# A change to a kernel

A Trainium2 kernel in raw Bass. Each change is traced through the code before it is run; then its result is given, and at the end why.

## The inputs

From the reference program:

~~~python
D_MODEL = 1024
BATCH = 1
SEQ = 1024
DEPTH = 1
DEC_BATCH = 1
DEC_SEQ = 64
PAST_LEN = 512
CHUNK = 64
Q_BLOCK = 128
N_MEM = 256
EPS = 1e-6
BRANCH_W = D_MODEL // 2
N_BRANCH = 3
SB_HEADS = 8
SB_DIM = BRANCH_W // SB_HEADS
SB_W = SB_HEADS * SB_DIM
GLA_HEADS = 4
GLA_DK = 64
GLA_DV = BRANCH_W // GLA_HEADS
GLA_K = GLA_HEADS * GLA_DK
GLA_V = GLA_HEADS * GLA_DV
GLA_RANK = 16
GLA_TAU = 16.0
MEM_HEADS = 4
MEM_DIM = BRANCH_W // MEM_HEADS
MEM_W = MEM_HEADS * MEM_DIM
SPLITS = (SB_W, SB_W, SB_W, GLA_K, GLA_K, GLA_V, GLA_RANK, GLA_V, MEM_W, N_BRANCH * D_MODEL)
IN_W = SB_W * 3 + GLA_K * 2 + GLA_V * 2 + GLA_RANK + MEM_W + N_BRANCH * D_MODEL
N_GROUPS = 4
EXPERTS_PER_GROUP = 8
N_EXPERTS = N_GROUPS * EXPERTS_PER_GROUP
TOP_K = 2
D_EXPERT = D_MODEL // 2
MOE_BLOCK = 128
kernel_name = 'hybrid_stream_sb_gla_hmoe_step'
~~~

The reference program's inputs, by name, type and shape:

~~~text
x_prompt: float32 [1, 1024, 1024]
x_sample: float32 [1, 64, 1024]
mem_prompt: float32 [1, 256, 1024]
cache_sb_k: float32 [1, 1, 512, 8, 64]
cache_sb_v: float32 [1, 1, 512, 8, 64]
state_gla: float32 [1, 1, 4, 64, 128]
cache_mem_k: float32 [1, 1, 256, 4, 128]
cache_mem_v: float32 [1, 1, 256, 4, 128]
norm_mix: float32 [1, 1024]
w_in: float32 [1, 1024, 6672]
w_gla_a2: float32 [1, 16, 256]
b_gla_a: float32 [1, 256]
gla_norm: float32 [1, 512]
norm_mem: float32 [1, 1024]
w_mem_kv: float32 [1, 1024, 1024]
w_branch: float32 [1, 3, 512, 1024]
w_out: float32 [1, 1024, 1024]
norm_ffn: float32 [1, 1024]
w_coarse: float32 [1, 1024, 4]
b_coarse: float32 [1, 4]
w_fine: float32 [1, 4, 1024, 8]
b_fine: float32 [1, 4, 8]
w_e_gate: float32 [1, 32, 1024, 512]
w_e_up: float32 [1, 32, 1024, 512]
w_e_down: float32 [1, 32, 512, 1024]
norm_final: float32 [1024]
~~~

## The kernel

This version passes the check below. Parts that the changes do not touch are left out, as marked.

~~~python
from contextlib import ExitStack
import concourse.bass as bass
from concourse import mybir
F32 = mybir.dt.float32
F32R = mybir.dt.float32r
BF16 = mybir.dt.bfloat16
I32 = mybir.dt.int32
U32 = mybir.dt.uint32
ACT = mybir.ActivationFunctionType
ALU = mybir.AluOpType
AX = mybir.AxisListType
P = 128
D = 1024
KC = D // P
SEQ, DEC = 1024, 64
T = SEQ + DEC
NT = 9
FULL = SEQ // P
GROUPS = [(0, 384), (384, 384), (768, 320)]
WIDE = [(0, 512), (512, 512), (1024, 64)]
PAST, NMEM, CH = 512, 256, 64
# ... lines 22 to 28 left out
NG, EPG, NE = 4, 8, 32
DE = 512
MAIN = 128
OVER = (2 * T) // (MAIN + 1)
SLOTS = (NE + OVER) * P
def rows_of(t):
    return P if t < FULL else DEC
# ... lines 36 to 50 left out
        last = nc.tensor.matmul(out, wh, xh, start=False, stop=(closes and i == len(parts) - 1))
    return last
def build(nc, io, stop_after=99):
# ... lines 54 to 59 left out
    ysd = nc.dram_tensor("expert_rows", (SLOTS, D), F32).ap()
    slot_tok = nc.dram_tensor("slot_token", (SLOTS + 2 * P, 1), I32).ap()
    uid = [0]
    def at(name, shape, dt, off):
        uid[0] += 1
        return nc.alloc_sbuf_tensor_at(f"{name}_{uid[0]}", shape, dt, offset=BASE + off)
    BASE = 16512
    TW = T * 4
    XH, XL = 0, KC * TW
    OS = 2 * KC * TW
    OG, OM = OS + 4 * TW, OS + 8 * TW
    RING = OS + 12 * TW
    CON = RING + 9 * 4096
# ... lines 73 to 79 left out
    ident = at("ident", [P, P], F32, CON)
# ... lines 81 to 87 left out
    def sems(ctx, prefix, names):
        return [ctx.semaphore(f"{prefix}_{n}") for n in names.split()]
# ... lines 90 to 162 left out
    with ExitStack() as own, Stage(nc) as ctx:
# ... lines 164 to 166 left out
        half = lambda t, i: t[:, 512 * i:512 * i + 512]
# ... lines 168 to 183 left out
        scored, sdone, scanned, tfilled, tcopied, used, ocopied, overlaid = sems(
# ... lines 185 to 271 left out
        def _(pool):
# ... lines 273 to 275 left out
            nc.gpsimd.affine_select(out=ident[:, :], in_=ident[:, :], compare_op=ALU.not_equal, fill=1.0,
                                    base=0, pattern=[[-1, P]], channel_multiplier=1)
            nc.gpsimd.affine_select(out=below[:, :], in_=ones[:, :], compare_op=ALU.is_gt, fill=0.0,
                                    base=0, pattern=[[-1, P]], channel_multiplier=1)
            nc.gpsimd.affine_select(out=above[:, :], in_=ones[:, :], compare_op=ALU.is_gt, fill=0.0,
                                    base=0, pattern=[[1, P]], channel_multiplier=-1)
# ... lines 282 to 300 left out
            nc.gpsimd.affine_select(out=over[:, T - DEC - P:T - DEC], in_=ones[:, :], compare_op=ALU.is_ge, fill=0.0,
                                    base=0, pattern=[[1, P]], channel_multiplier=-1)
# ... lines 303 to 784 left out
    G, E = [la, bs], [tt, qr]
    SM = CON + 2560
# ... lines 787 to 793 left out
    with ExitStack() as own, Stage(nc) as ctx:
        pj2, qk, ub, ob = [own.enter_context(nc.psum_tensor(n, [P, 1024], F32)) for n in ("gproj", "gpair", "gupd", "gout")]
        QB = [qk[:, 0:512], qk[:, 512:1024], ub[:, 0:512], ub[:, 512:1024], qk[:, 0:512]]
        TB, VB = ob[:, 0:512], [ob[:, 512:1024], qk[:, 512:1024], ub[:, 0:512]]
        half = lambda t, i: t[:, 512 * i:512 * i + 512]
# ... lines 799 to 806 left out
        row0, row1, mgain_in, msquared, mrooted, mnormed, mturned, mhigh, mlow, cache_in, scored, peaked, expd, scaled, \
            tturned, tcopied, outed, out_read, mstored = sems(
# ... lines 809 to 876 left out
        def _(pool):
# ... lines 878 to 889 left out
            pool.sem_inc(consts, 1)
        @block.tensor
        def _(pe):
# ... lines 893 to 916 left out
            def turn(p, kind, g):
# ... lines 918 to 920 left out
                else:
                    pe.wait_ge(drained, first["v", 2 * p + "ab".index(kind)] + g + 1)
# ... lines 923 to 935 left out
            def pair(p, t):
# ... lines 937 to 977 left out
            def squares(p, g):
# ... lines 979 to 982 left out
                last.then_inc(summed, 1)
# ... lines 984 to 1118 left out
        def _(act):
# ... lines 1120 to 1123 left out
            def drain(j):
                b, g = units[j]
                kind, i = BLOCKS[b]
                c0, n = (0, NMEM) if kind in ("mk", "mv") else GROUPS[g]
                act.wait_ge(projected, j + 1)
                scale = 1.0
                if kind == "q":
                    if i:
                        act.wait_ge(qd_ready, 1)
                    dst, scale = qr[:, c0:c0 + n], CH ** -0.5
                elif kind == "k":
                    if i:
                        act.wait_ge(turned, 3)
                    dst = ke[:, c0:c0 + n]
                elif kind == "v":
                    vi = 3 * i + g
                    if vi >= 4:
                        act.wait_ge(turned, [3, 12][(vi - 4) // 6] + (vi - 4) % 6 + 1)
                    dst = vT[vi % 4][:, 0:n]
                elif kind == "mq":
                    dst, scale = mqT[:, c0:c0 + n], P ** -0.5
                    act.wait_ge(mnormed, 2)
                elif kind in ("mk", "mv"):
                    dst = (mkT if kind == "mk" else mvT)[:, :]
                elif kind == "gate":
                    dst = sg[g][:, 0:n]
                else:
                    if i < 2:
                        act.wait_ge(qd_ready, 2)
                        act.wait_ge(ke_ready, 2)
                    else:
                        act.wait_ge(siled, i - 1)
                    dst = G[i % 2][:, c0:c0 + n]
                nc.scalar.activation(dst, half(pj2, j % 2)[:, 0:n], ACT.Copy, scale=scale).then_inc(drained, 1)
# ... lines 1158 to 1182 left out
            def root(p, g):
                c0, n = WIDE[g]
                act.wait_ge(summed, 3 * p + g + 1)
# ... lines 1186 to 1279 left out
        def _(ve):
# ... lines 1281 to 1314 left out
            def copy(p, kind, g):
# ... lines 1316 to 1321 left out
                dst, src = ken if kind == "k" else gvn, half(ub, e % 2)
# ... lines 1323 to 1334 left out
            def advance(p, t):
# ... lines 1336 to 1340 left out
                for u in range(rows_of(t) // CH):
                    c = 2 * t + u
                    src, dst = (c, c + 1) if c < 16 else (17, 18)
                    ve.drain()
                    nc.vector.scalar_tensor_tensor(out=S[:, dst, :], in0=S[:, src, :], scalar=dec[:, p, c:c + 1],
                                                   in1=half(ub, u)[:, 0:P], op0=ALU.mult, op1=ALU.add).then_inc(advanced, 1)
# ... lines 1347 to 1354 left out
            def silu(h):
# ... lines 1356 to 1361 left out
                ve.sem_inc(siled, 1)
# ... lines 1363 to 1487 left out
    banks = [top.enter_context(nc.psum_tensor(f"banks{i}", [P, 1024], F32)) for i in range(4)]
    PA, PB, TB, Z0, Z1, A0, A1, OB = [banks[i // 2][:, 512 * (i % 2):512 * (i % 2) + 512] for i in range(8)]
# ... lines 1490 to 1509 left out
    woh = [at("woh", [P, D], F32R, off + 4096 * k) for off in (OS + 16384, 0) for k in range(4)]
    tile_h = [at("tile_h", [P, KC, P], F32R, off) for off in (57344, RING + 16384)]
    tile_l = [at("tile_l", [P, KC, P], F32R, off) for off in (61440, RING + 20480)]
    xt = [at("xt", [P, D], F32, RING + 8192 + 4096 * i) for i in range(2)]
    gb = at("gb", [P, D], F32, RING + 24576)
    nrow = [at("nrow", [P, D], F32, o5 + 4096 * i) for i in range(2)]
    nT = at("nT", [P, KC, P], F32, o5 + 8192)
    hlast = at("hlast", [P, KC, P], F32, 65536)
    hrow = lambda n, rows: hlast[0:rows, :, :] if n == FULL else mixT[0:rows, :, n * P:n * P + P]
    wide = lambda ap: ap.rearrange("p (k c) -> p k c", c=P)
    wr = at("wr", [P, KC, NG + NE], F32, SM)
    br = at("br", [P, NG + NE], F32, SM + 1152)
    gcol = at("gcol", [P, KC], F32, SM + 1312)
# ... lines 1523 to 1529 stand in the diff
    partial = at("partial", [P, 1], F32, f + 448)
    assert f + 480 <= CON + 1024
    f = o5 + 12288
    oh = at("oh", [P, 2, NT, NE], F32, f)
    rk = at("rk", [P, NT, 2], F32, f + 2304)
    eid = at("eid", [P, NT, 2], F32, f + 2400)
    lgd = at("lgd", [P, NT, NG], F32, f + 2496)
    dif = at("dif", [P, NT], F32, f + 2656)
# ... lines 1538 to 1540 left out
    lgf = at("lgf", [P, NE], F32, f + 32)
    lgm = at("lgm", [P, NE], F32, f + 160)
# ... lines 1543 to 1545 left out
    pen = at("pen", [P, NG], F32, f + 448)
# ... lines 1547 to 1554 left out
    rms = at("rms", [P, NT], F32, f + 2208)
# ... lines 1556 to 1559 left out
    novi = at("novi", [P, NE], I32, f + 2912)
    pre = at("pre", [P, NE], F32, f + 3040)
    pair = at("pair", [P, NT, 2], F32, f + 3168)
    isov = at("isov", [P, NT, 2], F32, f + 3264)
    tot = at("tot", [P, NT], F32, f + 3360)
    zero32 = at("zero32", [P, NE], F32, f + 3424)
    cmp = at("cmp", [P, OVER, NE], F32, f + 3552)
    assert f + 3552 + 4 * OVER * NE <= CON
    which = [at("which", [P, 2, P], F32, OS + 49152 + 1024 * i) for i in range(2)]
    tokoh = [at("tokoh", [P, 2, NE], F32, OS + 51200 + 256 * i) for i in range(2)]
# ... lines 1570 to 1575 stand in the diff
    RAW, HI = 8, 6
    raw_at = [32768, 40960, 49152, 57344, 0, 8192, 16384, 24576]
    hig_at = [OS + 32768, OS + 40960, OS, OS + 8192, OS + 16384, OS + 24576]
    raw = [at("raw", [P, 2048], F32, off) for off in raw_at]
    low = [at("low", [P, 2048], F32R, off) for off in raw_at]
    hig = [at("hig", [P, 2048], F32R, off) for off in hig_at]
    def half_view(tile, q):
        return tile[:, :].rearrange("p (k n) -> p k n", k=2 if halves[q][0] == "d" else 4)
# ... lines 1584 to 1590 stand in the diff
    xel = [at("xel", [P, KC, P], F32R, e0 + 16384 + 4096 * i) for i in range(2)]
    hth = [at("hth", [P, 4, P], F32R, e0 + 24576 + 2048 * i) for i in range(2)]
    htl = [at("htl", [P, 4, P], F32R, e0 + 28672 + 2048 * i) for i in range(2)]
    assert e0 + 32768 <= f
    toks = at("toks", [P, NE], I32, f + 32)
    tcur = at("tcur", [P, 1], I32, f + 288)
    ye = [at("ye", [P, D], F32, o5 + 4096 * i) for i in range(2)]
# ... lines 1598 to 1600 left out
    wdx = at("wdx", [P, 4, D], F32, OS)
    xex = at("xex", [P, D], F32, OS + 16384)
    xtx = at("xtx", [P, KC, P], F32, OS + 20480)
# ... lines 1604 to 1613 stand in the diff
        q = place[kind, NE - 1, h]
        rows_at += [(raw_at[q % RAW] + 4096 * i, q + 1) for i in range(2)]
        if kind == "u":
# ... lines 1617 to 1630 stand in the diff
        g_in0, g_in1, b_in0, b_in1, g_high, g_low, b_high, b_low, o_high, o_low, projected, gated, branched, weighed, \
            merged, cleared = sems(ctx, "mx", "g_in0 g_in1 b_in0 b_in1 g_high g_low b_high b_low o_high o_low projected "
                                   "gated branched weighed merged cleared")
        wo_in = sems(ctx, "wo", "0 1 2 3 4 5 6 7")
        router_in, gain_in, wo_high, wo_low, x0, x1, thigh, tlow, mixed, hdone, sq_done, rooted, ndone, hturned, ncopied, \
            logged, picked, ranked, taken, placed, listed, filled, consts, kept0, kept1, expd, counted, found, again, halved, offset, gained, lastcopied, asked = sems(
                ctx, "rt", "router_in gain_in wo_high wo_low x0 x1 thigh tlow mixed hdone sq_done rooted ndone hturned ncopied "
                "logged picked ranked taken placed listed filled consts kept0 kept1 expd counted found again halved offset "
                "gained lastcopied asked")
        named, f0, f1, xturned, xhigh, xlow, used, high, lowed, silued, multiplied, gturned, hhigh, hlow, emptied, s0, s1, lefthalf, halfout, \
            *loaded = sems(ctx, "x", "named f0 f1 xturned xhigh xlow used high lowed silued multiplied gturned hhigh hlow "
                           "emptied s0 s1 lefthalf halfout " + " ".join(f"l{i}" for i in range(RAW)))
# ... lines 1643 to 1651 stand in the diff
        g_in, b_in, x_in, kept = [g_in0, g_in1], [b_in0, b_in1], [x0, x1], [kept0, kept1]
        fetched, stored = [f0, f1], [s0, s1]
        block = ctx.enter_context(nc.Block())
# ... lines 1655 to 1658 left out
        def further(eng, body):
            eng.wait_ge(found, 1)
            many = eng.value_load(ovi[0:1, OVER:OVER + 1], min_val=0, max_val=OVER)
            with eng.If(many > 0):
                if eng.engine == nc.gpsimd.engine:
                    for k in range(2):
                        for t in range(NT):
                            r = rows_of(t)
                            eng.indirect_dma_start(slot_tok, bass.IndirectOffsetOnAxis(ap=sidx[k][0:r, t:t + 1], axis=0),
                                                   tok[0:r, t:t + 1], None).then_inc(again, 16)
                    eng.wait_ge(again, 16 * 2 * NT)
                with eng.Fori(0, OVER // 2) as i:
                    for u in range(2):
                        with eng.If(many > i * 2 + u):
                            e = None
# ... lines 1674 to 1679 stand in the diff
                n, d = divmod(i, KC)
                if i > 2:
                    sp.wait_ge(projected, 3 * i - 6)
                c0 = C_GT + n * D + d * P
# ... lines 1684 to 1709 left out
            for q in range(3, len(halves)):
                if q >= RAW:
                    sp.wait_ge(used, q - RAW + 1)
                sp.dma_start(half_view(raw[q % RAW], q), half_src(q)).then_inc(loaded[q % RAW], 16)
            sp.wait_ge(used, len(halves))
            def body(b, e):
                sp.wait_ge(more_down, b + 1)
                sp.sem_inc(passed, 1)
                sp.dma_start(wgx[:, :, :], wgd[bass.ds(e, 1), :, :, :].rearrange("e p k n -> (e p) k n")).then_inc(more_g, 16)
                sp.dma_start(wux[:, :, :], wud[bass.ds(e, 1), :, :, :].rearrange("e p k n -> (e p) k n")).then_inc(more_u, 16)
                sp.dma_start(wdx[:, :, :], wdd[bass.ds(e, 1), :, :, :].rearrange("e p k n -> (e p) k n")).then_inc(more_d, 16)
            further(sp, body)
            sp.wait_ge(closed, 1)
            sp.dma_start(gf[:, :], io["norm_final"].partition_broadcast(P)).then_inc(norm_in, 16)
            for i, t in enumerate(TAIL[:-1]):
                r = rows_of(t)
                sp.wait_ge(finished, i + 1)
                sp.dma_start(yp[t * P:t * P + r, :] if t < FULL else ysm[:, :], yo[t][0:r, :]).then_inc(returned, 16)
            for half in range(2):
                t, c = TAIL[-1], slice(512 * half, 512 * half + 512)
                sp.wait_ge(finished, NT + half)
# ... lines 1731 to 1733 left out
        def _(pool):
            with nc.allow_non_contiguous_dma(reason="router weights, once"):
                pool.dma_start(wr[:, :, 0:NG], io["w_coarse"][0, :, :].rearrange("(k p) e -> p k e", p=P)).then_inc(router_in, 16)
# ... lines 1737 to 1740 left out
            pool.dma_start(br[:, 0:NG], io["b_coarse"][0, :].partition_broadcast(P)).then_inc(router_in, 16)
# ... lines 1742 to 1745 left out
            for b in range(OVER):
                pool.wait_ge(branched, 3 * b + 3)
                dst = ysd[b * P + NE * P:b * P + NE * P + P, :].rearrange("p (a c) -> p a c", c=256)
                pool.dma_start(dst, nil[:, :].unsqueeze(1).to_broadcast([P, D // 256, 256])).then_inc(cleared, 16)
            pool.wait_ge(cleared, 16 * OVER)
# ... lines 1751 to 1766 left out
            pool.sem_inc(consts, 1)
# ... lines 1768 to 1776 left out
            for n in range(NE):
                if n >= 2:
                    pool.wait_ge(xturned, 2 * n - 2)
                pool.indirect_dma_start(xe[n % 2][:, :], None, htd,
                                        bass.IndirectOffsetOnAxis(ap=toks[:, n:n + 1], axis=0)).then_inc(fetched[n % 2], 16)
                if n == 0:
                    pool.sem_inc(asked, 1)
            pool.wait_ge(xturned, 2 * NE)
            pool.wait_ge(found, 1)
# ... lines 1786 to 1798 stand in the diff
                pool.dma_start(tcur[:, :], slot_tok[bass.ds(b * P + NE * P, P), :]).then_inc(more_t, 16)
                pool.wait_ge(more_t, 16 * b + 16)
                pool.sem_inc(passed, 1)
# ... lines 1802 to 1817 stand in the diff
                u = i % 2
                if i > 1:
                    pe.wait_ge(g_low, i - 1)
                for g, (c0, m) in enumerate(GROUPS):
# ... lines 1822 to 1836 left out
            def project(n, half, k0, k1):
                u, rows = n % 2, rows_of(n)
# ... lines 1839 to 1847 left out
                for k in range(k0, k1):
                    if n == 0 and half == 0:
                        pe.wait_ge(wo_low, k + 1)
                    if n == FULL:
                        pair, out = tile_h[u][:, k, 0:2 * DEC], hbanks[u][half][:, :]
# ... lines 1853 to 1860 left out
            def turn(n, parts=(0, 1)):
                rows = rows_of(n)
# ... lines 1863 to 1872 left out
            def route(n, k0=0, k1=KC):
                rows = rows_of(n)
# ... lines 1875 to 1887 left out
            def count(n):
                rows = rows_of(n)
                pe.wait_ge(picked, n + 1)
                nc.tensor.matmul(OB[0:rows, 64:64 + NE], above[0:rows, 0:rows], oht[0:rows, :], start=True, stop=False)
                nc.tensor.matmul(OB[0:rows, 64:64 + NE], ones[:, 0:rows], ohs[:, :], start=False, stop=True).then_inc(ranked, 1)
# ... lines 1893 to 1895 left out
            def warm(count):
                for _ in range(count):
                    nc.tensor.transpose(OB[:, 0:P], ident[:, :], ident[:, :])
            def enlist(n):
                rows = rows_of(n)
# ... lines 1901 to 1943 left out
            nc.tensor.matmul(OB[:, 0:NE], ones[:, :], ohs[:, :], start=True, stop=True).then_inc(counted, 1)
# ... lines 1945 to 1957 left out
            def up(n, kind, bank):
                if n:
                    pe.wait_ge(silued if kind == "g" else multiplied, n)
                for h in range(2):
# ... lines 1962 to 1970 left out
                    last.then_inc(used, 1)
# ... lines 1972 to 1979 left out
            def down(n, h0=0, h1=2):
# ... lines 1981 to 1983 left out
                for h in range(h0, h1):
# ... lines 1985 to 1996 left out
                    last.then_inc(used, 1)
# ... lines 1998 to 2014 left out
            pe.sem_inc(more_down, 1)
            def body(b, e):
# ... lines 2017 to 2030 left out
                for k in range(4):
                    last = nc.tensor.transpose(TB[:, k * P:(k + 1) * P],
                                               glx[:, :].rearrange("p (c k) -> p k c", k=4)[:, k, :], ident[:, :])
# ... lines 2034 to 2039 left out
                        last = nc.tensor.matmul([Z0, Z1][half][:, :], htx[:, k, :],
                                                wdx[:, k, half * 512:half * 512 + 512], start=(k == 0), stop=(k == 3))
                last.then_inc(more_down, 1)
# ... lines 2043 to 2060 stand in the diff
                u = i % 2
                act.wait_ge(g_in[u], 16 * (i // 2))
                nc.scalar.activation(ghi[u][:, :, :], graw[u][:, :, :], ACT.Copy).then_inc(g_high, 1)
# ... lines 2064 to 2083 left out
            def tile_high(n):
                u, rows = n % 2, rows_of(n)
# ... lines 2086 to 2090 left out
                nc.scalar.activation(tile_h[u][:, :, 0:rows], mixT[:, :, n * P:n * P + rows], ACT.Copy).then_inc(thigh, 1)
            def norm(n):
# ... lines 2093 to 2099 left out
                nc.scalar.activation(rms[R, n:n + 1], rms[R, n:n + 1], ACT.Exp, scale=-0.5).then_inc(rooted, 1)
# ... lines 2101 to 2104 left out
            def norm_last():
# ... lines 2106 to 2113 left out
                nc.scalar.activation(rms[R, FULL:NT], rms[R, FULL:NT], ACT.Exp, scale=-0.5).then_inc(rooted, 1)
                act.drain()
                act.wait_ge(gained, 2)
                nc.scalar.activation(nrow[0][R, :], nrow[0][R, :], ACT.Copy, scale=rms[R, FULL:NT]).then_inc(ndone, 1)
            def n_copy(n):
                rows = rows_of(n)
# ... lines 2120 to 2128 left out
            def split_high(q):
# ... lines 2130 to 2132 left out
                if q >= HI:
                    act.wait_ge(used, q - HI + 1)
# ... lines 2135 to 2159 left out
            act.wait_ge(cleared, 16 * OVER)
# ... lines 2161 to 2187 left out
            nc.scalar.activation(dif[:, :], dif[:, :], ACT.Exp).then_inc(expd, 1)
# ... lines 2189 to 2193 left out
            def silu(n):
                act.wait_ge(used, place["g", n, 1] + 1)
# ... lines 2196 to 2201 left out
            def out(n):
                if n >= 2:
                    act.wait_ge(stored[n % 2], 16 * (n // 2))
                act.wait_ge(used, place["d", n, 1] + 1)
# ... lines 2206 to 2209 left out
                act.dma_start(ysd[n * P:(n + 1) * P, :], ye[n % 2][:, :]).then_inc(stored[n % 2], 16)
            def last_out():
# ... lines 2212 to 2216 left out
                act.dma_start(ysd[n * P:(n + 1) * P, 0:512], ye[n % 2][:, 0:512]).then_inc(stored[0], 16)
                act.wait_ge(used, len(halves))
                nc.scalar.activation(ye[n % 2][:, 512:D], PB[:, :], ACT.Copy).then_inc(emptied, 1)
                act.wait_ge(emptied, NE)
                act.dma_start(ysd[n * P:(n + 1) * P, 512:D], ye[n % 2][:, 512:D]).then_inc(stored[1], 16)
# ... lines 2222 to 2244 left out
            act.sem_inc(more_read, 1)
            act.sem_inc(more_out, 16)
            def body(b, e):
# ... lines 2248 to 2254 left out
                act.sem_inc(passed, 1)
                act.dma_start(ysd[bass.ds(b * P + NE * P, P), :], yex[:, :]).then_inc(more_out, 16)
                act.wait_ge(more_out, 16 * b + 32)
                act.sem_inc(passed, 1)
            further(act, body)
            act.wait_ge(s0, 16 * (NE // 2) + 16)
            act.wait_ge(s1, 16 * (NE // 2))
            act.sem_inc(written, 1)
            act.wait_ge(closed, 1)
            nc.scalar.preload_act_table_set("natural_log_exp_and_others")
            for i, t in enumerate(TAIL[:-1]):
                R = slice(0, rows_of(t))
                if t in ON_PE:
                    act.wait_ge(added, ON_PE.index(t) + 1)
                    total = banks[ON_PE.index(t)]
                else:
                    act.wait_ge(summed, i + 1 - sum(u in ON_PE for u in TAIL[:i]))
# ... lines 2272 to 2276 left out
                nc.scalar.activation(stat[R, 32 + t:33 + t], stat[R, 16 + t:17 + t], ACT.Exp, scale=-0.5).then_inc(inverted, 1)
            t = TAIL[-1]
            act.wait_ge(part_sum, 1)
            nc.scalar.activation(junk[:, 0:512], ya[t][:, 0:512], ACT.Square, scale=D ** -0.5,
                                 accum_out=stat[:, 48:49]).then_inc(part_square, 1)
            act.wait_ge(part_sum, 2)
            nc.scalar.activation(junk[:, 512:D], ya[t][:, 512:D], ACT.Square, scale=D ** -0.5, accum_out=stat[:, t:t + 1])
            act.drain()
            act.wait_ge(eps_added, 1)
            nc.scalar.activation(stat[:, 16 + t:17 + t], stat[:, t:t + 1], ACT.Ln, bias=stat[:, 48:49])
            act.drain()
            nc.scalar.activation(stat[:, 32 + t:33 + t], stat[:, 16 + t:17 + t], ACT.Exp, scale=-0.5).then_inc(inverted, 1)
        @block.vector
        def _(ve):
# ... lines 2291 to 2305 left out
            def weigh(i, g):
# ... lines 2307 to 2311 left out
                if n == 0:
                    nc.vector.tensor_tensor(mix, s, b, ALU.mult).then_inc(weighed, 1)
                    ve.sem_inc(merged, 1)
                else:
# ... lines 2316 to 2318 left out
                    nc.vector.tensor_tensor(mix, mix, t, ALU.add).then_inc(merged, 1)
# ... lines 2320 to 2322 left out
            def tile_low(n):
                u, rows = n % 2, rows_of(n)
                ve.wait_ge(thigh, n + 1)
                into = tile_h[u][:, :, DEC:2 * DEC] if n == FULL else tile_l[u][:, :, 0:rows]
                nc.vector.tensor_tensor(into, mixT[:, :, n * P:n * P + rows],
                                        tile_h[u][:, :, 0:rows].bitcast(F32), ALU.subtract).then_inc(tlow, 1)
            def residual(n, half):
# ... lines 2330 to 2334 left out
                rows = hrow(n, rows_of(n))[:, 4 * half:4 * half + 4, :]
# ... lines 2336 to 2341 left out
            def norm(n):
# ... lines 2343 to 2346 left out
                nc.vector.scalar_tensor_tensor(out=wide(nrow[u][R, :]), in0=hrow(n, rows_of(n)), scalar=rms[R, n:n + 1],
                                               in1=wide(gb[R, :]), op0=ALU.mult, op1=ALU.mult).then_inc(ndone, 1)
            def add_eps():
                ve.wait_ge(halved, 1)
                nc.vector.tensor_scalar(partial[0:DEC, :], partial[0:DEC, :], EPS, None, ALU.add).then_inc(offset, 1)
            def last_gain(half):
                R, c = slice(0, DEC), slice(half * 512, half * 512 + 512)
                if half == 0:
                    ve.wait_ge(kept[0], 16 * 4)
                nc.vector.tensor_tensor(wide(nrow[0][R, c]), hlast[R, 4 * half:4 * half + 4, :], wide(gb[R, c]),
# ... lines 2357 to 2361 left out
            def choose(n):
                R, rows = slice(0, rows_of(n)), rows_of(n)
                ve.wait_ge(logged, n + 1)
# ... lines 2365 to 2371 stand in the diff
                ve.drain()
                nc.vector.max_index(idx8[R, 0:8], top8[R, 0:8], lgc[R, :])
                nc.vector.tensor_scalar(lgd[R, n, :], lgc[R, 0:NG], top8[R, 0:1], None, ALU.subtract)
                ve.drain()
                nc.vector.tensor_copy(idf[R, :], idx8[R, 0:1])
# ... lines 2377 to 2385 stand in the diff
                nc.vector.max_index(idx8[R, 8:16], top8[R, 8:16], lgm[R, :])
                nc.vector.tensor_tensor(dif[R, n:n + 1], top8[R, 9:10], top8[R, 8:9], ALU.subtract)
                ve.drain()
                nc.vector.tensor_copy(eid[R, n, :], idx8[R, 8:10])
                ve.drain()
                for k in range(2):
                    nc.vector.tensor_scalar(oh[R, k, n, :], iot[R, 0:NE], eid[R, n, k:k + 1], None, ALU.is_equal)
                ve.drain()
                nc.vector.tensor_tensor(oht[R, :], oh[R, 0, n, :], oh[R, 1, n, :], ALU.add).then_inc(picked, 1)
# ... lines 2395 to 2397 left out
            def take(n):
                R, rows = slice(0, rows_of(n)), rows_of(n)
# ... lines 2400 to 2402 left out
                nc.vector.tensor_tensor(ohs[R, :], ohs[R, :], oht[R, :], ALU.add).then_inc(taken, 1)
# ... lines 2404 to 2489 left out
            def multiply(n):
                ve.wait_ge(silued, n + 1)
                ve.wait_ge(used, place["u", n, 1] + 1)
# ... lines 2493 to 2512 left out
            def order():
# ... lines 2514 to 2527 left out
                nc.vector.tensor_scalar(isov[:, :, :], rk[:, :, :], float(MAIN), None, ALU.is_ge)
            def slots():
                for k in range(2):
                    nc.vector.tensor_tensor(oh[:, k, :, :], oh[:, k, :, :], pre[:, :].unsqueeze(1).to_broadcast([P, NT, NE]),
                                            ALU.mult)
                ve.drain()
                for k in range(2):
                    nc.vector.tensor_reduce(pair[:, :, k], oh[:, k, :, :], AX.X, ALU.add)
                ve.drain()
                nc.vector.tensor_tensor(isov[:, :, :], isov[:, :, :], pair[:, :, :], ALU.mult)
                nc.vector.scalar_tensor_tensor(out=eid[:, :, :], in0=eid[:, :, :], scalar=float(P), in1=rk[:, :, :],
                                               op0=ALU.mult, op1=ALU.add)
# ... lines 2540 to 2553 stand in the diff
                if n < NE:
                    split_low(q0 + 4)
                    split_low(q0 + 5)
# ... lines 2557 to 2574 left out
            def body(b, e):
                ve.wait_ge(more_turned, b + 1)
                nc.vector.tensor_copy(xtx[:, 0:4, :].rearrange("p a b -> p (a b)"), A0[:, :])
                nc.vector.tensor_copy(xtx[:, 4:8, :].rearrange("p a b -> p (a b)"), A1[:, :]).then_inc(more_copied, 1)
                ve.wait_ge(more_silued, b + 1)
                nc.vector.tensor_tensor(glx[:, :], glx[:, :], PB[:, :], ALU.mult).then_inc(more_mult, 1)
# ... lines 2581 to 2593 stand in the diff
                r = rows_of(t)
                ve.wait_ge(inverted, TAIL.index(t) + 1)
# ... lines 2596 to 2604 stand in the diff
                if TAIL[i] not in ON_PE:
                    add(TAIL[i])
# ... lines 2607 to 2618 stand in the diff
            ve.wait_ge(part_square, 1)
            nc.vector.tensor_scalar(stat[:, 48:49], stat[:, 48:49], EPS, None, ALU.add).then_inc(eps_added, 1)
            scale(TAIL[-2])
            ve.wait_ge(inverted, NT)
            for half in range(2):
                c = slice(512 * half, 512 * half + 512)
                nc.vector.scalar_tensor_tensor(out=yo[t][:, c], in0=ya[t][:, c], scalar=stat[:, 32 + t:33 + t],
                                               in1=gf[:, c], op0=ALU.mult, op1=ALU.mult).then_inc(finished, 1)
# ... lines 2627 to 2648 left out
~~~

## The check

Each version is built for the chip and then run in the instruction-level simulator with its race detector on. The run must end, and the outputs must be finite and agree with the reference within bounds. A version can fail by a data race, a semaphore race, a deadlock, NaN or inf, wrong values, a read of memory that it has not written, or a refusal by the build. The simulator fills memory that was never written with NaN and refuses most reads of bytes that still belong to an earlier tile.

## Change 1, to the kernel above

~~~diff
--- before.py
+++ after.py
@@ -1523,7 +1523,6 @@
     f = CON + 512
     wts = at("wts", [P, NT, 2], F32, f)
     sidx = [at("sidx", [P, NT], I32, f + 96 + 64 * k) for k in range(2)]
-    lidx = [at("lidx", [P, NT], I32, CON + 1024 + 64 * k) for k in range(2)]
     ovi = at("ovi", [P, OVER + 1], I32, f + 224)
     ovf = at("ovf", [P, OVER + 1], F32, f + 320)
     eps = at("eps", [P, 1], F32, f + 416)
@@ -1570,6 +1569,7 @@
     wgd = io["w_e_gate"][0, :, :, :].rearrange("e (p k) n -> e p k n", p=P)
     wud = io["w_e_up"][0, :, :, :].rearrange("e (p k) n -> e p k n", p=P)
     wdd = io["w_e_down"][0, :, :, :].rearrange("e (p k) n -> e p k n", p=P)
+    expert_at = lambda n: n % NG * EPG + n // NG
     halves = [(kind, n, h) for m in range(NE + 1) for kind, n in (("g", m), ("u", m), ("d", m - 1))
               for h in range(2) if 0 <= n < NE]
     place = {half: q for q, half in enumerate(halves)}
@@ -1584,7 +1584,7 @@
     def half_src(q):
         kind, n, h = halves[q]
         k = 2 if kind == "d" else 4
-        return {"g": wgd, "u": wud, "d": wdd}[kind][n, :, k * h:k * h + k, :]
+        return {"g": wgd, "u": wud, "d": wdd}[kind][expert_at(n), :, k * h:k * h + k, :]
     e0 = OS + 49152
     xe = [at("xe", [P, D], F32, e0 + 4096 * i) for i in range(2)]
     xeh = [at("xeh", [P, KC, P], F32R, e0 + 8192 + 4096 * i) for i in range(2)]
@@ -1604,10 +1604,8 @@
     glx = at("glx", [P, DE], F32, OS + 24576)
     htx = at("htx", [P, 4, P], F32, OS + 26624)
     yex = at("yex", [P, D], F32, OS + 28672)
-    LATE = (NE - 3) * P
-    TWICE = 6
-    TAIL = [TWICE, FULL, *range(TWICE + 1, FULL), *range(TWICE)]
-    landed = lambda t: 64 if t < TWICE else 32
+    LATE = (NE - NG) * P
+    TAIL = [6, FULL, 7, *range(6)]
     spent = lambda kind, n, h: place[kind, n, h] + 1
     rows_at = [(e0, 0), (e0 + 4096, 0), (e0 + 8192, spent("u", NE - 2, 1)), (e0 + 16384, spent("u", NE - 2, 1))]
     for kind, h in (("g", 0), ("g", 1), ("u", 0), ("u", 1)):
@@ -1617,14 +1615,14 @@
             rows_at += [(hig_at[q % HI] + 4096 * i, q + 1) for i in range(2)]
     rows_at += [(e0 + 12288, spent("u", NE - 1, 1)), (e0 + 20480, spent("u", NE - 1, 1))]
     assert len(rows_at) == 2 * NT
-    ya = [at("ya", [P, D], F32, rows_at[2 * t][0]) for t in range(NT)]
-    yb = [at("yb", [P, D], F32, rows_at[2 * t + 1][0]) for t in range(NT)]
+    ya = [at("ya", [P, D], F32, rows_at[TAIL.index(t)][0]) for t in range(NT)]
+    yb = [at("yb", [P, D], F32, rows_at[NT + TAIL.index(t)][0]) for t in range(NT)]
     ys_ = [nc.alloc_semaphore(name=f"rows_in{t}") for t in range(NT)]
     yo = [at("yo", [P, D], F32, 4096 * i if i < FULL else OS) for i in range(NT)]
     gf = at("gf", [P, D], F32, OS + 4096)
     junk = at("junk", [P, D], F32, OS + 8192)
     ON_PE = TAIL[0:NT - 1:2]
-    dg = at("dg", [P, 2 * len(ON_PE), P], F32, OS + 12288)
+    dg = at("dg", [P, len(ON_PE), P], F32, OS + 12288)
     fours = lambda t: t[:, :].rearrange("p (k n) -> p k n", k=4)
     twos = lambda t: t[:, :].rearrange("p (k n) -> p k n", k=2)
     with Stage(nc) as ctx:
@@ -1643,9 +1641,9 @@
         more_t, more_in, more_g, more_u, more_d, more_turned, more_copied, more_hidden, more_silued, more_mult, more_hturned, \
             more_hcopied, more_down, more_read, more_out, passed = sems(
                 ctx, "o", "t in g u d turned copied hidden silued mult hturned hcopied down read out passed")
-        norm_in, diagonal, summed, added, inverted, finished, returned, closed, written, part_sum, part_square, eps_added = sems(
+        norm_in, diagonal, summed, added, inverted, finished, returned, closed, written, part_sum, part_square, eps_added, settled, redone, based = sems(
             ctx, "z", "norm_in diagonal summed added inverted finished returned closed written part_sum "
-                      "part_square eps_added")
+                      "part_square eps_added settled redone based")
         ctx.held += ys_
         yp = io["out0"].rearrange("b t d -> (b t) d")
         ysm = io["out1"].rearrange("b t d -> (b t) d")
@@ -1674,6 +1672,15 @@
                             if eng.engine == nc.sync.engine:
                                 e = eng.value_load(ovi[0:1, bass.ds(i * 2 + u, 1)], min_val=0, max_val=NE - 1)
                             body(i * 2 + u, e)
+                if eng.engine == nc.gpsimd.engine:
+                    eng.wait_ge(written, 1)
+                    for t in range(NT):
+                        r = rows_of(t)
+                        eng.wait_ge(ys_[t], 16)
+                        eng.indirect_dma_start(ya[t][0:r, :], None, ysd,
+                                               bass.IndirectOffsetOnAxis(ap=sidx[0][0:r, t:t + 1], axis=0),
+                                               bounds_check=SLOTS - 1, oob_is_err=False).then_inc(redone, 16)
+                    eng.wait_ge(redone, 16 * NT)
         @block.sync
         def _(sp):
             for i in range(STEPS):
@@ -1786,13 +1793,12 @@
             pool.wait_ge(s0, 16 * (LATE // P + 1) // 2)
             pool.wait_ge(s1, 16 * (LATE // P // 2))
             pool.wait_ge(used, spent("u", NE - 2, 1))
-            for t in range(TWICE):
+            for i, t in enumerate(TAIL):
                 r = rows_of(t)
-                for k, dst in enumerate((ya, yb)):
-                    pool.wait_ge(used, rows_at[2 * t + k][1])
-                    pool.indirect_dma_start(dst[t][0:r, :], None, ysd[0:LATE, :],
-                                            bass.IndirectOffsetOnAxis(ap=sidx[k][0:r, t:t + 1], axis=0),
-                                            bounds_check=LATE - 1, oob_is_err=False).then_inc(ys_[t], 16)
+                pool.wait_ge(used, rows_at[i][1])
+                pool.indirect_dma_start(ya[t][0:r, :], None, ysd[0:LATE, :],
+                                        bass.IndirectOffsetOnAxis(ap=sidx[0][0:r, t:t + 1], axis=0),
+                                        bounds_check=LATE - 1, oob_is_err=False).then_inc(ys_[t], 16)
             def body(b, e):
                 pool.wait_ge(more_down, b + 1)
                 pool.sem_inc(passed, 1)
@@ -1802,16 +1808,14 @@
                 pool.indirect_dma_start(xex[:, :], None, htd,
                                         bass.IndirectOffsetOnAxis(ap=tcur[:, :], axis=0)).then_inc(more_in, 16)
             further(pool, body)
+            pool.sem_inc(settled, 1)
             pool.wait_ge(written, 1)
             for t in TAIL:
                 r = rows_of(t)
-                if t < TWICE:
-                    pool.wait_ge(ys_[t], 32)
-                for k, dst in enumerate((ya, yb)):
-                    rows = (lidx if t < TWICE else sidx)[k]
-                    pool.indirect_dma_start(dst[t][0:r, :], None, ysd,
-                                            bass.IndirectOffsetOnAxis(ap=rows[0:r, t:t + 1], axis=0),
-                                            bounds_check=SLOTS - 1, oob_is_err=False).then_inc(ys_[t], 16)
+                pool.wait_ge(ys_[t], 16)
+                pool.indirect_dma_start(yb[t][0:r, :], None, ysd,
+                                        bass.IndirectOffsetOnAxis(ap=sidx[1][0:r, t:t + 1], axis=0),
+                                        bounds_check=SLOTS - 1, oob_is_err=False).then_inc(ys_[t], 16)
         @block.tensor
         def _(pe):
             def gate(i):
@@ -2043,18 +2047,31 @@
             further(pe, body)
             pe.sem_inc(closed, 1)
             warm(30)
+            def sum_early(j):
+                t = ON_PE[j]
+                pe.wait_ge(based, TAIL.index(t) + 1)
+                for half in range(2):
+                    c = slice(512 * half, 512 * half + 512)
+                    nc.tensor.matmul(banks[j][:, c], ident[:, :], ya[t][:, c], start=True, stop=False, skip_group_check=True)
+            def sum_late(j):
+                t = ON_PE[j]
+                pe.wait_ge(ys_[t], 32)
+                for half in range(2):
+                    c = slice(512 * half, 512 * half + 512)
+                    last = nc.tensor.matmul(banks[j][:, c], dg[:, j, :], yb[t][:, c], start=False, stop=True,
+                                            skip_group_check=True)
+                last.then_inc(added, 1)
+            sum_early(0)
+            sum_early(1)
             pe.wait_ge(written, 1)
-            warm(40)
+            warm(26)
             pe.wait_ge(diagonal, 1)
-            for j, t in enumerate(ON_PE):
-                for half in range(2):
-                    out, c = banks[j][:, 512 * half:512 * half + 512], slice(512 * half, 512 * half + 512)
-                    if half == 0:
-                        pe.wait_ge(ys_[t], landed(t))
-                    nc.tensor.matmul(wide(out), ident[:, :], hrow(t, P)[:, 4 * half:4 * half + 4, :], start=True, stop=False)
-                    nc.tensor.matmul(out, dg[:, 2 * j, :], ya[t][:, c], start=False, stop=False)
-                    last = nc.tensor.matmul(out, dg[:, 2 * j + 1, :], yb[t][:, c], start=False, stop=True)
-                last.then_inc(added, 1)
+            sum_late(0)
+            sum_early(2)
+            sum_late(1)
+            sum_early(3)
+            sum_late(2)
+            sum_late(3)
         @block.scalar
         def _(act):
             def w_high(i):
@@ -2365,7 +2382,9 @@
                 ve.wait_ge(rooted, n + 1)
                 nc.vector.scalar_tensor_tensor(out=lgc[R, 0:NG], in0=OB[R, 0:NG], scalar=rms[R, n:n + 1], in1=br[R, 0:NG],
                                                op0=ALU.mult, op1=ALU.add)
-                nc.vector.scalar_tensor_tensor(out=lgf[R, :], in0=OB[R, NG:NG + NE], scalar=rms[R, n:n + 1], in1=br[R, NG:],
+                nc.vector.scalar_tensor_tensor(out=lgf[R, :].rearrange("p (e g) -> p e g", g=NG),
+                                               in0=OB[R, NG:NG + NE].rearrange("p (g e) -> p e g", g=NG),
+                                               scalar=rms[R, n:n + 1], in1=br[R, NG:].rearrange("p (g e) -> p e g", g=NG),
                                                op0=ALU.mult, op1=ALU.add)
                 ve.drain()
                 nc.vector.max(top8[R, 0:8], lgc[R, :])
@@ -2377,9 +2396,9 @@
                 ve.drain()
                 nc.vector.tensor_scalar(pen[R, :], iot[R, 0:NG], idf[R, :], -3e38, ALU.not_equal, ALU.mult)
                 ve.drain()
-                nc.vector.tensor_tensor(lgm[R, :].rearrange("p (g e) -> p g e", g=NG),
-                                        lgf[R, :].rearrange("p (g e) -> p g e", g=NG),
-                                        pen[R, :].unsqueeze(2).to_broadcast([rows, NG, EPG]), ALU.add)
+                nc.vector.tensor_tensor(lgm[R, :].rearrange("p (e g) -> p e g", g=NG),
+                                        lgf[R, :].rearrange("p (e g) -> p e g", g=NG),
+                                        pen[R, :].unsqueeze(1).to_broadcast([rows, EPG, NG]), ALU.add)
                 ve.drain()
                 nc.vector.max(top8[R, 8:16], lgm[R, :])
                 ve.drain()
@@ -2540,14 +2559,26 @@
                 ve.drain()
                 nc.vector.tensor_tensor(eid[:, :, :], eid[:, :, :], isov[:, :, :], ALU.add)
                 ve.drain()
-                nc.vector.tensor_scalar(isov[:, :, :], eid[:, :, :], float(LATE), float(1 << 20), ALU.is_lt, ALU.mult)
-                ve.drain()
-                nc.vector.tensor_tensor(isov[:, :, :], isov[:, :, :], eid[:, :, :], ALU.add)
+                nc.vector.tensor_tensor(tot[:, :], eid[:, :, 1], eid[:, :, 0], ALU.is_lt)
+                nc.vector.tensor_tensor(pair[:, :, 0], eid[:, :, 0], eid[:, :, 1], ALU.min)
+                nc.vector.tensor_tensor(pair[:, :, 1], eid[:, :, 0], eid[:, :, 1], ALU.max)
+                nc.vector.tensor_scalar(novi[:, 0:OVER], ovi[:, 0:OVER], 2, None, ALU.arith_shift_right)
                 ve.drain()
                 for k in range(2):
-                    nc.vector.tensor_copy(sidx[k][:, :], eid[:, :, k])
-                    last = nc.vector.tensor_copy(lidx[k][:, :], isov[:, :, k])
-                last.then_inc(found, 1)
+                    nc.vector.tensor_copy(sidx[k][:, :], pair[:, :, k])
+                nc.vector.tensor_tensor(isov[:, :, :], wts[:, :, ::-1], tot[:, :].unsqueeze(2).to_broadcast([P, NT, 2]), ALU.mult)
+                nc.vector.tensor_scalar(dif[:, :], tot[:, :], -1.0, 1.0, ALU.mult, ALU.add)
+                nc.vector.tensor_copy(cmp[:, 0, 0:OVER], novi[:, 0:OVER])
+                nc.vector.tensor_scalar(ovf[:, 0:OVER], ovf[:, 0:OVER], float(EPG), None, ALU.mult)
+                ve.drain()
+                nc.vector.tensor_tensor(wts[:, :, :], wts[:, :, :], dif[:, :].unsqueeze(2).to_broadcast([P, NT, 2]), ALU.mult)
+                nc.vector.scalar_tensor_tensor(out=ovf[:, 0:OVER], in0=cmp[:, 0, 0:OVER], scalar=1.0 - NE, in1=ovf[:, 0:OVER],
+                                               op0=ALU.mult, op1=ALU.add)
+                ve.drain()
+                nc.vector.tensor_tensor(wts[:, :, :], wts[:, :, :], isov[:, :, :], ALU.add)
+                nc.vector.tensor_copy(ovi[:, 0:OVER], ovf[:, 0:OVER])
+                ve.drain()
+                ve.sem_inc(found, 1)
             x_low(0)
             for n in range(NE + 1):
                 q0 = place["g", n, 0] if n < NE else place["d", NE - 1, 0]
@@ -2581,13 +2612,14 @@
                 ve.wait_ge(more_hturned, b + 1)
                 nc.vector.tensor_copy(htx[:, :, :].rearrange("p a b -> p (a b)"), TB[:, :]).then_inc(more_hcopied, 1)
             further(ve, body)
-            ve.wait_ge(closed, 1)
+            def base(t):
+                r = rows_of(t)
+                ve.wait_ge(ys_[t], 16)
+                nc.vector.scalar_tensor_tensor(out=wide(ya[t][0:r, :]), in0=wide(ya[t][0:r, :]), scalar=wts[0:r, t, 0:1],
+                                               in1=hrow(t, r), op0=ALU.mult, op1=ALU.add).then_inc(based, 1)
             def add(t):
                 r = rows_of(t)
-                ve.wait_ge(ys_[t], landed(t))
-                nc.vector.scalar_tensor_tensor(out=wide(ya[t][0:r, :]), in0=wide(ya[t][0:r, :]), scalar=wts[0:r, t, 0:1],
-                                               in1=hrow(t, r), op0=ALU.mult, op1=ALU.add)
-                ve.drain()
+                ve.wait_ge(ys_[t], 32)
                 nc.vector.scalar_tensor_tensor(out=ya[t][0:r, :], in0=yb[t][0:r, :], scalar=wts[0:r, t, 1:2],
                                                in1=ya[t][0:r, :], op0=ALU.mult, op1=ALU.add).then_inc(summed, 1)
             def scale(t):
@@ -2596,9 +2628,12 @@
                 total = banks[ON_PE.index(t)] if t in ON_PE else ya[t]
                 nc.vector.scalar_tensor_tensor(out=yo[t][0:r, :], in0=total[0:r, :], scalar=stat[0:r, 32 + t:33 + t],
                                                in1=gf[0:r, :], op0=ALU.mult, op1=ALU.mult).then_inc(finished, 1)
+            ve.wait_ge(settled, 1)
+            for t in TAIL:
+                base(t)
+            ve.wait_ge(closed, 1)
             for j, t in enumerate(ON_PE):
-                for k in range(2):
-                    last = nc.vector.tensor_scalar(dg[:, 2 * j + k, :], ident[:, :], wts[:, t, k:k + 1], None, ALU.mult)
+                last = nc.vector.tensor_scalar(dg[:, j, :], ident[:, :], wts[:, t, 1:2], None, ALU.mult)
             last.then_inc(diagonal, 1)
             ve.wait_ge(norm_in, 16)
             for i in range(NT - 1):
@@ -2607,12 +2642,9 @@
                 if i >= 2:
                     scale(TAIL[i - 2])
             t = TAIL[-1]
-            ve.wait_ge(ys_[t], landed(t))
+            ve.wait_ge(ys_[t], 32)
             for half in range(2):
                 c = slice(512 * half, 512 * half + 512)
-                nc.vector.scalar_tensor_tensor(out=wide(ya[t][:, c]), in0=wide(ya[t][:, c]), scalar=wts[:, t, 0:1],
-                                               in1=hrow(t, P)[:, 4 * half:4 * half + 4, :], op0=ALU.mult, op1=ALU.add)
-                ve.drain()
                 nc.vector.scalar_tensor_tensor(out=ya[t][:, c], in0=yb[t][:, c], scalar=wts[:, t, 1:2],
                                                in1=ya[t][:, c], op0=ALU.mult, op1=ALU.add).then_inc(part_sum, 1)
             scale(TAIL[-3])
~~~

### Trace

1. Hunks in order.
   - `lidx` is removed.
   - `expert_at` is added, and `half_src` reads weights through it.
   - `LATE` goes from 29·128 to 28·128. `TAIL` keeps its value [6,8,7,0,1,2,3,4,5]. `TWICE` and `landed` go.
   - `ya` and `yb` are placed by `TAIL.index(t)`, and `dg` shrinks to 4 matrices.
   - Semaphores `settled`, `redone` and `based` are new.
   - `further` gets a redo gather on Pool.
   - The early gather takes `sidx[0]` into `ya` for nine tiles. The late gather takes `sidx[1]` into `yb`.
   - PE's final sum splits into `sum_early` and `sum_late` on `banks[j]`.
   - `choose` permutes the logits, and `slots` orders the pairs, swaps `wts` and translates `ovi`.
   - DVE gets `base(t)`, and `add` loses its first operation and its drain.

2. Is the expert order consistent? Slot n holds expert `n % 4 * 8 + n // 4`. `lgf` is written as (e g), so column n is e = n//4, g = n%4. `pen[R, :].unsqueeze(1)` varies with g. For n = 0, 5, 31 the experts are 0, 9, 31, and the columns hold (g,e) = (0,0), (1,1), (3,7). They match.

3. Overflow numbers: `ovf*8 + (n>>2)*(1-32)` gives 8n − 31·(n//4). For n = 5 that is 40 − 31 = 9, and for n = 31 it is 248 − 217 = 31. Column `OVER` of `ovi`, the count, is untouched. `ve.drain()` and then `ve.sem_inc(found, 1)` follow the final copy into `ovi`, so the loads in `further` see it. How `ovf` was filled is left out.

4. Weight swap: `tot` is 1 when slot 1 lies below slot 0. `isov` takes the reversed weights times `tot`, and `wts` takes weights times (1 − tot), then the sum. A drain separates the reversed read from the in-place write, and another precedes the sum. Swapped `sidx` pairs scatter the same tokens. All operands are in SBUF and small. Where the original `wts` is formed is left out.

5. Can the early gather skip a row and leave it unwritten? Both choices share one group, so without overflow their slots differ by at least 4 and the smaller is at most 27. That row is below 3584. A smaller slot of 28 or more needs an overflowed partner, hence `many > 0`, and then the redo gather writes `ya` with `bounds_check=SLOTS - 1`. `settled` comes after it, so `base` sees complete rows.

6. The early waits: `16 * (LATE // P + 1) // 2` is 16·29//2 = 232, where the old value was 240. Slots 0..27 give 14 even stores, 224. The wait therefore needs half of store 28's increments. `out(28)` waits `stored[0]` ≥ 224 before issuing, so all 14 earlier stores have landed by the time 232 is met. The partial count is odd, but rows of store 28 start at 3584, outside `ysd[0:LATE]`. `s1` waits 224, which is 14 odd stores. Store 28 needs nothing from Pool after its last fetch, so no hang follows.

7. Addresses: `rows_at` indices 0..8 are written early, a subset of the earlier 0..11. q for g31 half 0 is 4+30·6 = 184, raw slot 0 at 32768, released at `used` ≥ 185. Indices 4 to 8 cover g0, g1 and the first piece of u0, each with its own wait. `yb` uses 9..17 only after `written`. `dg` takes 2048 bytes after `closed`. These hold.

8. Does the redo deadlock? Pool waits `written` inside its `further`. ACT raises it after its own `further` and the stores, with no visible wait on `settled`. Then `redone` reaches 144. PE raises `closed` before `sum_early`, so DVE and SP proceed. `based` indices for 6,7,1,3 are 1,3,5,7. No cycle is visible.

9. PSUM on PE. Before the change, all writes to `banks[j]` came after `pe.wait_ge(written, 1)`. Now `sum_early(0)` and `sum_early(1)` come first. `banks[0]` holds PA and PB, and `banks[1]` holds TB and Z0. `sum_early(0)` with half 1 writes `banks[0][:, 512:1024]`, exactly PB. ACT's `last_out` reads it: `act.wait_ge(used, len(halves))`, then `activation(ye[n % 2][:, 512:D], PB[:, :], ...)`.

10. What orders that read before the new matmul? PE waits `based` ≥ 1. `base(6)` waits `settled` and `ys_[6]` ≥ 16. With `many` = 0, `settled` follows Pool's early gathers, which wait on `s0` ≥ 232, `s1` ≥ 224 and `used` values for n = 31's gate and up halves, all before the final down half. DVE's preceding work is multiply and splitting, with no printed wait on `emptied`. None of these needs ACT's copy of PB.

11. `warm(30)` writes OB only and merely spends time. The `further` body would bring waits such as `more_read`, but it is skipped without overflow. PE's lines 1998 to 2014 are left out, and a wait on `emptied` there would close this. None is printed, and `more_read` after `last_out` looks like the signal that protects the overflow body. The Trainium skill's PSUM page says a TensorE write and a ScalarE read of one bank and quadrant collide, and that a semaphore must guard them. The printed lines leave the pair unordered.

12. DVE neighbours: `base(8)` writes `ya[8]`, and `add(8)` reads it as `in1`. The old `ve.drain()` is gone. Between them stand seven other `base` operations, `ve.wait_ge(closed, 1)`, four `dg` operations and waits on `norm_in` and `ys_[8]`, none of which is `based` or a drain. The Trainium skill's Vector page reports one intervening operation as enough on the chip in its measurement, yet says a same-engine read-after-write is not made safe by order alone. This is a second, weaker exposure. The last tile is covered better: its `add` follows `scale` calls that wait on `inverted`.

13. Later PSUM pieces: `sum_early(2)` and `sum_early(3)` follow `written`, and each `sum_late` uses start=False on the same bank after its `sum_early`, so accumulation is sound. Warm transposes clear bits only in OB's bank, before `sum_early(3)`.

14. Weighing: arithmetic, layout and the overflow redo hold. The riskiest change is the PE write to PB moved ahead of `written` while ACT's last read of PB has no printed order against it. The lost drain on `ya` comes second. The forecast is a data race, with the reservation that PE's hidden lines might hold the missing wait.

Verdict before the run: it fails with a data race (chance of passing: 32 in 100).

### Result

The version failed with a semaphore race.

~~~text
SemaphoreRace: Pool (I-8266) waits for semaphore $182 x_s0 >= 232, which can be met part-way through Activation (I-16895) (incremented it to 224), Activation (I-16961) (incremented it to 240): on hardware the wait may pass before all of it has landed.
~~~

## Trying a fix

Step 6 computed 232 and the counts around it, but wrongly passed the partial count as harmless. The message says that Pool (I-8266) waits for `x_s0` >= 232, while Activation I-16895 brings it to 224 and I-16961 to 240. The change makes `LATE // P` 28. Multiplication precedes floor division here, so `16 * (LATE // P + 1) // 2` is 464 // 2 = 232, half of a DMA's increment of 16; with the old 29 it gave a whole 240. Slots 0 to 27 hold 14 even stores, hence 224. The repair must round the store count before multiplying. That keeps `LATE`; waiting for 240 would add a store that `ysd[0:LATE]` never reads. The `s1` wait already has its division inside parentheses, giving 224, and needs no change.

~~~diff
--- before.py
+++ after.py
@@ -1791,5 +1791,5 @@
             pool.wait_ge(xturned, 2 * NE)
             pool.wait_ge(found, 1)
-            pool.wait_ge(s0, 16 * (LATE // P + 1) // 2)
+            pool.wait_ge(s0, 16 * ((LATE // P + 1) // 2))
             pool.wait_ge(s1, 16 * (LATE // P // 2))
             pool.wait_ge(used, spent("u", NE - 2, 1))
~~~

The wait becomes 224, exactly the 14 even stores of slots 0 to 27. `out(28)` waits for `stored[0]` >= 224 before its store, so the increment to 240 is ordered after those counted, and the early gather needs no more. The patch adds no wait. Two faults may still show: the matmul into PB before `written`, against ACT's copy, and `add` reading `ya` without a drain. Left-out waits may cover the first, so passing is about even. Chance of passing: 54 in 100.

The patched version failed with a data race.

~~~text
RaceCondition: Single-core race (core 0)
READ(ya_328_7425) without proper synchronization with prior op WRITE(ya_328_7425) which is DVE instruction #1254, but this READ is only synchronized with DVE instructions through #1252.
Prior Instruction I-18882 : DVE TensorScalarPtr wait:S[rows_in8]>=16 out=[dt.float32@ya_328_7425_set:[[1024, 64], [1, 1024]]] in=[dt.float32@ya_328_7425_set:[[1024, 64], [1, 1024]], dt.float32@wts_231_7328_set+16:[[18, 64], [1, 1]], dt.float32@hlast_227_7324_set:[[1024, 64], [1, 1024]]] op0=AluOpType.mult reverse0=False op1=AluOpType.add reverse1=False apply_transpose=False is_tensor_scalar_addr=False is_scalar_tensor_tensor=True is_tensor_tensor_scan=False negate_second_output=False  update:S[z_based]++1
[cut]
~~~

### A second try, on top of the first

The semaphore race is gone; the fault it hid, the second exposure of step 12, now shows. The message names DVE's instruction #1254, I-18882, which waits for `rows_in8` >= 16, covers 64 partitions and raises `z_based`: that is `base(8)` writing `ya[8]`. The read is ordered only after DVE through #1252. The message is cut before it names the reader; by the printed lines it is likely `add(8)`, since tile 8 is outside `ON_PE` and ACT reads it only after `summed`. `add` used to drain between its two operations; the change moved the first into `base` and dropped the drain. Neither `closed` nor `ys_[8]` follows that write. The DVE adds of tiles 0, 2, 4 and 5, the last by halves, have the same gap. One drain after the `base` loop covers all.

~~~diff
--- before.py
+++ after.py
@@ -2632,4 +2632,5 @@
             for t in TAIL:
                 base(t)
+            ve.drain()
             ve.wait_ge(closed, 1)
             for j, t in enumerate(ON_PE):
~~~

The drain stands after all nine `base` writes and before every `add`, so each DVE read of `ya` follows a finished write. It waits for nothing outside DVE, so it brings no deadlock, count or space. The PE write to PB from step 10 remains; `sum_early(0)` probably ran before the reported read without a complaint, which suggests that a left-out wait covers it. A later fault in the reordered tail is the main doubt. Chance of passing: 77 in 100.

The patched version passed the check.

The run confirms both repairs in the simulator; the patched version was not run on a chip. The drain cures the race on `ya`. "The DVE adds of tiles 0, 2, 4 and 5" did not have "the same gap": `scale(6)` precedes them, and its `inverted` follows `diagonal`, raised after every `base`. That a left-out wait covers PB is a guess.

## Why change 1 failed

By itself a DMA semaphore shows that data has landed only at whole completions, as the Trainium skill's DMA page says; 29 slots happened to give one.

On a chip the old wait is likely harmless (not run): `out(28)` waits for all fourteen earlier stores before issuing its own. Only the checker objects.

Queue order on DVE does not by itself order a read after a write: a drain or semaphore chain must. The drain in `add` once did. By the measurement that step 12 cites, the eleven DVE operations between `base(8)` and `add(8)` may already have been enough on a chip, so the new drain may matter only to the check.

The trace in hindsight. Step 6 reached the first fault and closed it. It noted that "The wait therefore needs half of store 28's increments", then showed that the bytes are safe, and assumed that safe bytes satisfy the check. The check lists a semaphore race separately from a data race. Since each store adds 16, a threshold that is no multiple of 16 falls inside one completion, which was enough to forecast a semaphore race.

Steps 9 to 11 instead based the forecast on PE's early write to `PB`. The patched version leaves that order alone and passes, so the simulator raises no race there. What orders the pair is not printed, and the pass settles nothing about the chip.

Step 12 ranked the lost drain on `ya` as the weaker exposure. It was the one that the check refused once the first fault was gone. The step had listed what stands between `base(8)` and `add(8)` and found no wait on `based` and no drain there; since none of the waits it listed follows that write through another engine either, this was enough to forecast that race.

To carry over. When a constant inside a DMA semaphore threshold changes, recompute the threshold and check that it is a whole multiple of each completion's increment, here 16, and that it counts every completion the reader needs. A partial count can fail the check as a semaphore race even where other waits keep the bytes safe. When a write moves away from its reader on the same engine, keep a drain or a semaphore chain between them; other operations in between do not satisfy the check.
